# A change to a kernel

A Trainium2 kernel in raw Bass. Each change is traced through the code before it is run; then its result is given, and at the end why.

## The inputs

From the reference program:

~~~python
D_MODEL = 1024
BATCH = 1
SEQ = 256
DEPTH = 2
HEAD_DIM = 64
SWA_Q_HEADS = 8
SWA_KV_HEADS = 2
SWA_G = SWA_Q_HEADS // SWA_KV_HEADS
DSA_Q_HEADS = 8
DSA_KV_HEADS = 1
DSA_G = DSA_Q_HEADS // DSA_KV_HEADS
IDX_HEADS = 8
IDX_DIM = 32
TOPK_MAX = 256
WINDOW = 128
BLOCK = 128
ROPE_THETA = 10000.0
PLE_DIM = 256
MIX_WIDTH = (SWA_Q_HEADS + DSA_Q_HEADS) * HEAD_DIM
D_FF = -(-(8 * D_MODEL) // (3 * 256)) * 256
DN_ALPHA = (2 * DEPTH) ** 0.25
DN_BETA = (8 * DEPTH) ** -0.25
LN_EPS = 1e-5
NEG = -1e30
IN_SIZES = (SWA_Q_HEADS * HEAD_DIM, SWA_KV_HEADS * HEAD_DIM, SWA_KV_HEADS * HEAD_DIM,
            DSA_Q_HEADS * HEAD_DIM, DSA_KV_HEADS * HEAD_DIM, DSA_KV_HEADS * HEAD_DIM,
            IDX_HEADS * IDX_DIM, IDX_DIM, IDX_HEADS)
IN_COLS = sum(IN_SIZES)
MEM_LEN = 256
MLA_HEADS = 8
MLA_NOPE = 64
MLA_ROPE = 32
MLA_V = 64
MLA_Q_RANK = 384
MLA_KV_RANK = 256
ROPE_BASE = 10000.0
NSA_HEADS = 8
NSA_KV_HEADS = 2
NSA_GROUP = NSA_HEADS // NSA_KV_HEADS
NSA_DH = 64
def setup_inputs(seed=0):
    out = dict(first_inputs(seed))
    for name, value in second_inputs(seed + 1).items():
        if name != "x":
            out[name + "_2"] = value
    return out
def setup_inputs(seed=0):
    import zlib
    import numpy as np
    out = dict(_drawn_inputs(seed))
    spreads = {}
    factors = {'attn_sinks': 8.0,
     'idx_k_g': 7.342,
     'idx_k_b': 8.0,
     'ln_in_g_2': 2.711,
     'ln_mem_g_2': 8.0,
     'ln_mem_b_2': 5.586,
     'mla_cq_g_2': 8.0,
     'mla_ckv_g_2': 8.0,
     'nsa_pe_k_2': 8.0,
     'nsa_w1_k_2': 3.11,
     'nsa_b1_k_2': 8.0,
     'nsa_w2_k_2': 3.294,
     'nsa_pe_v_2': 8.0,
     'nsa_b1_v_2': 8.0,
     'ffn_conv_b_2': 6.466}
    for name, (base, spread) in spreads.items():
        noise = np.random.default_rng([zlib.crc32(name.encode()), seed]).standard_normal(out[name].shape)
        drawn = base * np.exp(spread * noise) if base else spread * noise
        out[name] = __import__('jax').numpy.asarray(drawn.astype(out[name].dtype))
    for name, factor in factors.items():
        out[name] = (out[name] * factor).astype(out[name].dtype)
    return out
~~~

## The kernel

This version passes the check below. Parts that the changes do not touch are left out, as marked.

~~~python
from contextlib import ExitStack
import math
import numpy as np
import concourse.bass as bass
from concourse import mybir
F32 = mybir.dt.float32
F32R = mybir.dt.float32r
I32 = mybir.dt.int32
ALU = mybir.AluOpType
ACT = mybir.ActivationFunctionType
AX = mybir.AxisListType
P = 128
S = 256
NT = S // P
D = 1024
KD = D // P
L = 2
TC = 256
FF = 2816
FS = FF // TC
H = 8
DH = 64
# ... lines 23 to 31 left out
IN1_ORDER = (6, 5, 3, 4, 0, 1, 2)
CQ, CKV, KR, NQ, KC, KSL, VSL, KWN, VWN, GL, IN2 = 0, 384, 640, 672, 1184, 1440, 1568, 1696, 1824, 1952, 1976
QR, KVR = 384, 256
# ... lines 35 to 40 stand in the diff
def constants():
# ... lines 42 to 57 left out
    out = {
        "ident": np.eye(P), "causal": causal, "band": band, "alibi": alibi.reshape(P, H * S),
        "cmpbias": cmp.reshape(P, NT * H * (NC + 1)), "valid": valid,
# ... lines 61 to 66 stand in the diff
        return a.rearrange("(k p) n -> p k n", p=P)
    def ffn(block, l, gate, up, down):
# ... lines 69 to 74 left out
        for s in range(1, FS):
# ... lines 76 to 85 stand in the diff
            tiles.append(((1, "pg", l, k), rows(w["w_pg"][l])[:, :, k * TC:(k + 1) * TC]))
        gu = rows(w["w_gu"][l])
        ffn(1, l, gu[:, :, 0:FF], gu[:, :, FF:2 * FF], rows(w["w_down"][l]))
    for l in range(L):
        for k in range(8):
            tiles.append(((2, "in", l, k), rows(w["w_in_2"][l])[:, :, k * TC:min((k + 1) * TC, IN2)]))
        for k in range(2):
            tiles.append(((2, "uq", l, k), rows(w["mla_w_uq_2"][l])[:, :, k * 384:(k + 1) * 384]))
# ... lines 94 to 101 stand in the diff
        ffn(2, l, up[:, :, FF:2 * FF], up[:, :, 0:FF], rows(w["ffn_w_down_2"][l]))
    return tiles, {key: c for c, (key, _) in enumerate(tiles)}
# ... lines 104 to 116 left out
def build(nc, w, c, out):
# ... lines 118 to 123 stand in the diff
        def sb(name, shape, dt=F32):
            return ctx.enter_context(nc.sbuf_tensor(name, [P] + shape, dt))
        def sem(name):
            return ctx.enter_context(nc.semaphore(name))
        with nc.sbuf_tensor("raw", [P, NL, 2048], F32) as raw:
            pass
        wlo = sb("wlo", [NL, 2048], F32R)
        whi = sb("whi", [NW, 2048], F32R)
        xtok = sb("xtok", [NT, D])
        sy = sb("sy", [2, 2048])
        xhi = sb("xhi", [KD, S], F32R)
        xlo = sb("xlo", [KD, S], F32R)
        gb = sb("gb", [2, D])
        r1 = sb("r1", [4096])
        r2 = sb("r2", [4608])
# ... lines 139 to 144 stand in the diff
        band = sb("band", [S])
# ... lines 146 to 167 left out
        memhi = sb("memhi", [KD, S], F32R)
        memlo = sb("memlo", [KD, S], F32R)
# ... lines 170 to 187 left out
        psw = ctx.enter_context(nc.psum_tensor("psw", [P, 4, 512], F32))
        psa = ctx.enter_context(nc.psum_tensor("psa", [P, 4, 512], F32))
# ... lines 190 to 192 left out
        tile_done = sem("tile_done")
# ... lines 194 to 199 left out
        gb_loaded = sem("gb_loaded")
# ... lines 201 to 210 left out
        x_ready = sem("x_ready")
        act_turned = sem("act_turned")
        act_hi = sem("act_hi")
        act_ready = sem("act_ready")
# ... lines 215 to 236 left out
        o_ready = sem("o_ready")
# ... lines 238 to 243 left out
        mem_loaded = sem("mem_loaded")
# ... lines 245 to 268 left out
        cmp_turned = sem("cmp_turned")
# ... lines 270 to 276 stand in the diff
        xexp_done = sem("xexp_done")
# ... lines 278 to 282 left out
        prow = r3[:, 0:5 * P].rearrange("p (j c) -> p j c", j=5)
# ... lines 284 to 290 stand in the diff
        proj1 = r1[:, 0:NT * IN1].rearrange("p (t c) -> p t c", t=NT)
        roped = r2[:, 0:NT * 13 * P].rearrange("p (t c) -> p t c", t=NT)
        omix = r2[:, 0:NT * D].rearrange("p (t c) -> p t c", t=NT)
        headT = r3[:, 0:13 * S].rearrange("p (b s) -> p b s", b=13)
# ... lines 295 to 301 stand in the diff
        proj2 = r1[:, 0:NT * IN2].rearrange("p (t c) -> p t c", t=NT)
        qm = r2[:, 0:NT * H * MD].rearrange("p (t c) -> p t c", t=NT)
# ... lines 304 to 320 left out
        xkT = r1[:, 0:2048].rearrange("p (k s) -> p k s", k=KD)
        xvt = r1[:, 2048:4096].rearrange("p (t d) -> p t d", t=NT)
# ... lines 323 to 329 left out
        def tile_view(buf, n, i):
            ap = tiles[i][1]
            kt, cols = ap.shape[1], ap.shape[2]
            return buf[:, i % n, 0:kt * cols].rearrange("p (k c) -> p k c", k=kt)
# ... lines 334 to 336 left out
        def bank2(ps, b):
# ... lines 338 to 374 stand in the diff
        last_tiles = []
        for l in range(L):
# ... lines 377 to 385 stand in the diff
        const_dmas = [(causal[:], c["causal"]), (band[:], c["band"])]
        for l in range(L):
# ... lines 388 to 414 left out
        block = ctx.enter_context(nc.Block())
        @block.sync
        def _(sp):
            for t in range(NT):
                sp.dma_start(xtok[:, t, :], w["x"][0, t * P:(t + 1) * P, :]).then_inc(x_loaded, 16)
# ... lines 420 to 450 stand in the diff
                    for dst, src in angle_dmas:
                        sp.dma_start(dst, src).then_inc(angles_loaded, 16)
                if i >= 2:
                    for dst, src, loaded in small[0:8]:
# ... lines 455 to 460 stand in the diff
                i = ti[key]
                if i in pool_tiles:
                    pe.wait_ge(lo_pool, sum(1 for x in pool_tiles if x <= i))
                else:
                    pe.wait_ge(lo_ready, i + 1 - sum(1 for x in pool_tiles if x <= i))
                return tile_view(whi, NW, ti[key]), tile_view(wlo, NL, ti[key])
            def product(o, lh, ll, rh, rl, first, last):
                pe.matmul(o, lh, rh, start=first, stop=False)
                pe.matmul(o, lh, rl, start=False, stop=False)
                return pe.matmul(o, ll, rh, start=False, stop=last)
            def by_tokens(key, outs, ah, al, ready=None):
                wh, wl = take(key)
                kt = wh.shape[1]
                for t in range(NT):
                    for k in range(kt):
                        if ready is not None and t == 0 and k % 2 == 0:
                            pe.wait_ge(act_ready, 4 * turn[ready] + k // 2 + 1)
                        tok = slice(t * P, (t + 1) * P)
                        ins = product(outs[t], ah[:, k, tok], al[:, k, tok], wh[:, k, :], wl[:, k, :],
                                      k == 0, k == kt - 1)
                    if key in part and t == 0:
                        ins.then_inc(part_done, 1)
                ins.then_inc(tile_done, 1)
            def by_features(key, bank, ah, al, ready=None):
                wh, wl = take(key)
                kt = wh.shape[1]
                for ch in range(TC // P):
                    for k in range(kt):
                        if ready is not None and ch == 0 and k % 2 == 0:
                            pe.wait_ge(act_ready, 4 * turn[ready] + k // 2 + 1)
                        cols = slice(ch * P, (ch + 1) * P)
                        ins = product(bank[:, ch, :], wh[:, k, cols], wl[:, k, cols], ah[:, k, :], al[:, k, :],
                                      k == 0, k == kt - 1)
                ins.then_inc(tile_done, 1)
# ... lines 495 to 502 left out
            def norm_turns(key, ps, src=xtok):
                pe.wait_ge(x_ready, NT * (norms[key]["n"] + 1))
                turns(src, ps)
            def p_turns(l, bank):
                pe.wait_ge(p_loaded, 16 * (l + 1))
                for kk in range(2):
                    for t in range(NT):
# ... lines 510 to 515 stand in the diff
                for i in range(first, first + count + 2):
                    if i < first + count:
                        u, hf = divmod(i, 2)
                        kind, t = units[u][2:]
# ... lines 520 to 523 left out
                        for b in range(2):
                            for a in range(2):
                                h = a * 4 + hf * 2 + b
# ... lines 527 to 544 stand in the diff
                    if first <= i - 1 < first + count:
                        n = i - 1
                        u, hf = divmod(n, 2)
                        kind, t = units[u][2:]
# ... lines 549 to 587 left out
            for l in range(L):
                pe.wait_ge(p_ready, l + 1)
                wh, wl = take((1, "pp", l, 0))
                for k4 in range(4):
# ... lines 592 to 597 left out
                    ins.then_inc(pp_part if k4 < 3 else tile_done, 1)
                x_in = (1, "in", 0) if l == 0 else (1, "2", l - 1)
                norm_turns(x_in, psa)
                for q, k in enumerate(IN1_ORDER):
# ... lines 602 to 605 left out
                    cols = min(TC, IN1 - k * TC)
# ... lines 607 to 613 stand in the diff
# ... lines 614 to 658 left out
                for k in range(4):
                    bank = bank2(psw, k)
# ... lines 661 to 668 left out
            for l in range(L):
                x_in = (2, "in", 0) if l == 0 else (2, "3", l - 1)
                for k in range(8):
                    if k >= 4:
                        pe.wait_ge(proj2_ready, 8 * l + k - 3)
                    cols = min(TC, IN2 - k * TC)
# ... lines 675 to 685 stand in the diff
# ... lines 686 to 789 left out
                pe.wait_ge(o_ready, unit0(2, l) + 6)
                turns(omix, psw)
# ... lines 792 to 814 stand in the diff
                            ins = pe.matmul(psw[:, 2 * t + h // 2, (h % 2) * S:(h % 2 + 1) * S],
                                            xqT[:, 2 * h + kk, t * P:(t + 1) * P], xkT[:, 2 * h + kk, :],
# ... lines 817 to 842 left out
        def _(act):
            nxt = [0]
            def split(i):
                act.wait_ge(tile_loaded[i % NL], 16 * (i // NL + 1))
                if i >= NW:
                    act.wait_ge(tile_done, i - NW + 1)
                nc.scalar.activation(tile_flat(whi, NW, i), tile_flat(raw, NL, i), ACT.Copy).then_inc(hi_ready, 1)
            def serve(key):
                while nxt[0] <= min(ti[key] + NW, n_tiles - 1):
                    split(nxt[0])
                    nxt[0] += 1
            def turned_hi(key, ps, hi=xhi):
                for b in range(4):
                    act.wait_ge(act_turned, 4 * turn[key] + b + 1)
                    nc.scalar.activation(hi[:, 2 * b:2 * b + 2, :], bank2(ps, b), ACT.Copy).then_inc(act_hi, 1)
# ... lines 858 to 863 stand in the diff
                for i in range(first, first + count + 1):
                    if i < first + count:
                        u, hf = divmod(i, 2)
                        kind, t = units[u][2:]
# ... lines 868 to 873 left out
                        for b in range(2):
                            for a in range(2):
                                h = a * 4 + hf * 2 + b
                                ins = nc.scalar.activation(soft[:, u % 2, h, 0:nk], soft[:, u % 2, h, 0:nk], ACT.Exp,
# ... lines 878 to 883 stand in the diff
                            act.wait_ge(pt_done, m + 1)
                            if m >= 4:
# ... lines 886 to 891 stand in the diff
            split(2)
            nxt[0] = 3
            for l in range(L):
                for k4 in range(4):
                    if k4 < 3:
                        act.wait_ge(pp_part, 3 * l + k4 + 1)
                    else:
                        act.wait_ge(tile_done, ti[(1, "pp", l, 0)] + 1)
                    nc.scalar.activation(ple[:, :, k4 * TC:(k4 + 1) * TC], bank2(psw, k4),
                                         ACT.Copy).then_inc(pp_ready, 1)
# ... lines 902 to 906 left out
                for q, k in enumerate(IN1_ORDER):
                    cols = min(TC, IN1 - k * TC)
                    act.wait_ge(tile_done, ti[(1, "in", l, k)] + 1)
# ... lines 910 to 915 stand in the diff
                        nc.scalar.activation(pcol[:, j, 0:n], psa[:, 2 + j // 4, (j % 4) * P:(j % 4) * P + n], ACT.Copy)
# ... lines 917 to 941 left out
                for s in range(FS + 1):
                    f = FS * l + s
                    if s < FS:
# ... lines 945 to 947 left out
                        act.wait_ge(tile_done, ti[(1, "g", l, s)] + 1)
# ... lines 949 to 951 left out
                    if s == FS and l + 1 < L:
                        p_high(l + 1, 2 * ((l + 1) * FS % 2))
                    if s >= 1:
                        serve((1, "d", l, s - 1))
            for l in range(L):
                turned_hi((2, "in", 0) if l == 0 else (2, "3", l - 1), psw)
                for k in range(8):
                    cols = min(TC, IN2 - k * TC)
                    act.wait_ge(tile_done, ti[(2, "in", l, k)] + 1)
# ... lines 961 to 968 stand in the diff
# ... lines 969 to 975 left out
                for j in range(2):
                    act.wait_ge(tile_done, ti[(2, "uq", l, j)] + 1)
# ... lines 978 to 1005 left out
                for b in range(4):
                    act.wait_ge(mla_turned, 8 * l + b + 5)
                    nc.scalar.activation(mkT[0:MD, 2 * b:2 * b + 2, :], bank2(psa, b)[0:MD], ACT.Copy).then_inc(mla_ready, 1)
# ... lines 1009 to 1012 left out
                nc.scalar.activation(pcT, psa[:, 0, :].rearrange("p (j q) -> p j q", j=4), ACT.Copy).then_inc(cmp_pT, 1)
                attention(2, l)
# ... lines 1015 to 1033 stand in the diff
                    serve((2, "xq", l, k))
# ... lines 1035 to 1073 left out
        def _(dve):
# ... lines 1075 to 1080 left out
            def serve(key):
                while nxt[0] <= min(ti[key] + NW, n_tiles - 1):
                    if nxt[0] not in pool_tiles:
                        split(nxt[0])
                    nxt[0] += 1
            def norm(key, x, chunks, before=lambda t: None):
                nm = norms[key]
                for t in range(NT):
                    before(t)
                    dve.drain()
# ... lines 1091 to 1098 stand in the diff
                    dve.drain()
                    v.scalar_tensor_tensor(out=x[:, t, :], in0=x[:, t, :], scalar=rstd[:, t:t + 1],
                                           in1=nm["place"][:, 1, :], op0=ALU.mult, op1=ALU.add).then_inc(x_ready, 1)
            def half_stats(x, t):
                for half in range(2):
                    v.bn_stats(stats[:, t, half, :], x[:, t, half * 512:(half + 1) * 512])
            def turned_lo(key, ps, hi=xhi, lo=xlo):
                for b in range(4):
                    dve.wait_ge(act_hi, 4 * turn[key] + b + 1)
                    ks = slice(2 * b, 2 * b + 2)
                    v.tensor_tensor(lo[:, ks, :], bank2(ps, b), hi[:, ks, :].bitcast(F32),
                                    ALU.subtract).then_inc(act_ready, 1)
# ... lines 1111 to 1155 left out
            def residual_norm(keys, norm_key):
                def piece(k, ts, ps):
# ... lines 1158 to 1163 left out
                for k in range(3):
                    dve.wait_ge(tile_done, ti[keys[k]] + 1)
# ... lines 1166 to 1172 stand in the diff
                    piece(3, slice(t, t + 1), residual_banks(keys[3])[t].unsqueeze(1))
                norm(norm_key, xtok, 4, last)
            def ffn_norm(block, l, norm_key, join):
                key = (block, "d", l, FS - 1)
                def last(t):
                    if t == 0:
                        dve.wait_ge(part_done, part[key])
                    else:
                        dve.wait_ge(tile_done, ti[key] + 1)
# ... lines 1182 to 1234 left out
            for l in range(L):
# ... lines 1236 to 1241 left out
                for q, k in enumerate(IN1_ORDER):
# ... lines 1243 to 1267 left out
                    if q == 2:
                        for t in range(NT):
# ... lines 1270 to 1272 left out
                            rope(x, cos32[:, t, :], sin32[:, t, :], a, b, [
                                (roped[:, t, 10 * P:12 * P].rearrange("p (h d) -> p h d", h=8), lambda z: z[:, 0:8, :]),
# ... lines 1275 to 1280 stand in the diff
                            x = proj1[:, t, QB:QB + 576].rearrange("p (h d) -> p h d", h=9)
                            a = t1[:, 0:576].rearrange("p (h d) -> p h d", h=9)
                            b = t2[:, 0:576].rearrange("p (h d) -> p h d", h=9)
                            rope(x, cos64[:, t, :], sin64[:, t, :], a, b, [
                                (roped[:, t, 5 * P:9 * P].rearrange("p (r a d) -> p a r d", a=2, d=DH),
                                 lambda z: z[:, 0:8, :].rearrange("p (a r) d -> p a r d", a=2)),
                                (roped[:, t, 9 * P:10 * P].rearrange("p (h d) -> p h d", h=2),
                                 lambda z: z[:, 8:9, :].broadcast_to([P, 2, DH]))]).then_inc(qkb_roped, 1)
# ... lines 1289 to 1318 left out
                def finish(u, kind, t):
# ... lines 1320 to 1322 left out
                    v.reciprocal(rden[:, u % 2, :], den[:, u % 2, :])
# ... lines 1324 to 1330 stand in the diff
                turned_lo((1, "mix", l), psw)
# ... lines 1332 to 1375 left out
            for l in range(L):
                turned_lo((2, "in", 0) if l == 0 else (2, "3", l - 1), psw)
                for k in range(8):
                    serve((2, "in", l, k))
                    if k == 2:
# ... lines 1381 to 1401 left out
# ... lines 1402 to 1412 stand in the diff
                    v.tensor_copy(cT_hi[:, ks, :], ctmp[:, ks, :])
# ... lines 1414 to 1497 left out
                def finish2(u, kind, t):
# ... lines 1499 to 1505 stand in the diff
                        return
# ... lines 1507 to 1510 left out
                    v.tensor_tensor(omix[:, t, 512:1024], omix[:, t, 512:1024], otmp[:], ALU.add).then_inc(o_ready, 1)
# ... lines 1512 to 1523 stand in the diff
                    dve.wait_ge(xs_done, NT * l + t + 1)
# ... lines 1525 to 1574 left out
        def _(pool):
            g = nc.gpsimd
            def norm_scale(key):
                for t in range(NT):
# ... lines 1579 to 1586 stand in the diff
                                        tile_flat(whi, NW, i).bitcast(F32), ALU.subtract).then_inc(lo_pool, 1)
# ... lines 1588 to 1590 left out
            pool.wait_ge(tables_ready, 1)
# ... lines 1592 to 1597 stand in the diff
                t2 = pt[:, 2:4, :].rearrange("p a b -> p (a b)")[:, 384:1024].rearrange("p (h d) -> p h d", h=10)
                for t in range(NT):
# ... lines 1600 to 1606 left out
                                    t2[:, 0:8, :].rearrange("p (a r) d -> p a r d", a=2), ALU.add)
# ... lines 1608 to 1613 stand in the diff
                if l == L - 1:
                    norm_scale((2, "in", 0))
                low_parts(ti[(1, "d", l, FS - 1)])
# ... lines 1617 to 1624 stand in the diff
# ... lines 1625 to 1627 left out
                for e in range(2):
# ... lines 1629 to 1635 stand in the diff
                low_parts(ti[(2, "d", l, FS - 1)])
# ... lines 1637 to 1660 left out
~~~

## The check

Each version is built for the chip and then run in the instruction-level simulator with its race detector on. The run must end, and the outputs must be finite and agree with the reference within bounds. A version can fail by a data race, a semaphore race, a deadlock, NaN or inf, wrong values, a read of memory that it has not written, or a refusal by the build. The simulator fills memory that was never written with NaN and refuses most reads of bytes that still belong to an earlier tile.

## Change 1, to the kernel above

~~~diff
--- before.py
+++ after.py
@@ -35,6 +35,8 @@
 NC = 15
 MD = 96
 KVW = 160
+SLOTS1 = (0, 1, 2, 3, 4, 5, 6, 7)
+SLOTS2 = (0, 1, 2, 4, 6, 7, 8, 10)
 NL = 5
 NW = 3
 SWA, DSA, SLC, WIN, MLA = "swa", "dsa", "slc", "win", "mla"
@@ -61,6 +63,8 @@
         "inv": np.broadcast_to(inv, (P, 32)), "mcos": np.cos(ang), "msin": np.sin(ang),
     }
     return {k: np.ascontiguousarray(v, dtype=np.float32) for k, v in out.items()}
+def during_attention(block, l):
+    return [(block - 1, 4 * l + k) for k in range(4)]
 def plan_tiles(w):
     tiles = []
     def rows(a):
@@ -76,10 +80,14 @@
             gu(s)
             d(s - 1)
         d(FS - 1)
+    def memory_tiles(block, l):
+        for lm, k in during_attention(block, l):
+            tiles.append(((2, "kv", lm, k), rows(w["xa_wkv_2"][lm])[:, :, k * TC:(k + 1) * TC]))
     for l in range(L):
         tiles.append(((1, "pp", l, 0), rows(w["w_pp"][l])))
         for k in IN1_ORDER:
             tiles.append(((1, "in", l, k), rows(w["w_in"][l])[:, :, k * TC:min((k + 1) * TC, IN1)]))
+        memory_tiles(1, l)
         for k in range(4):
             tiles.append(((1, "o", l, k), rows(w["w_o"][l])[:, :, k * TC:(k + 1) * TC]))
         for k in range(4):
@@ -94,8 +102,8 @@
         tiles.append(((2, "ukv", l, 0), rows(w["mla_w_ukv_2"][l])))
         tiles.append(((2, "w1", l, 0), rows(w["nsa_w1_k_2"][l])))
         tiles.append(((2, "w1", l, 1), rows(w["nsa_w1_v_2"][l])))
-        for name, key, n in (("out", "w_out_2", 4), ("kv", "xa_wkv_2", 8), ("xq", "xa_wq_2", 4),
-                             ("xo", "xa_wo_2", 4)):
+        memory_tiles(2, l)
+        for name, key, n in (("out", "w_out_2", 4), ("xq", "xa_wq_2", 4), ("xo", "xa_wo_2", 4)):
             for k in range(n):
                 tiles.append(((2, name, l, k), rows(w[key][l])[:, :, k * TC:(k + 1) * TC]))
         up = rows(w["ffn_w_up_2"][l])
@@ -118,6 +126,11 @@
     tiles, ti = plan_tiles(w)
     units, chunk0 = plan_units()
     n_tiles = len(tiles)
+    slots = {1: SLOTS1, 2: SLOTS2}
+    def memory_slot(block, l, step):
+        if step not in slots[block]:
+            return None
+        return 16 * (block - 1) + 8 * l + slots[block].index(step)
     def unit0(block, l):
         return next(u for u, x in enumerate(units) if x[0] == block and x[1] == l)
     with ExitStack() as ctx:
@@ -139,6 +152,7 @@
         r3 = sb("r3", [4096])
         rt = sb("rt", [2048])
         pt = sb("pt", [4, 512])
+        plo = sb("plo", [512], F32R)
         rr = sb("rr", [2560], F32R)
         ident = sb("ident", [P])
         causal = sb("causal", [S])
@@ -270,7 +284,10 @@
         cmp_pT = sem("cmp_pT")
         cmp_pv = sem("cmp_pv")
         cmp_o = sem("cmp_o")
-        kv_ready = sem("kv_ready")
+        kv_part = sem("kv_part")
+        kv_staged = sem("kv_staged")
+        kv_stored = sem("kv_stored")
+        kv_loaded = sem("kv_loaded")
         xq_ready = sem("xq_ready")
         xs_done = sem("xs_done")
         xmax_done = sem("xmax_done")
@@ -284,7 +301,7 @@
         angs = r3[:, 1024:1024 + 6 * NT * 32].rearrange("p (j c) -> p j c", j=6)
         iscore = r3[:, 13 * S:13 * S + NT * S].rearrange("p (t k) -> p t k", t=NT)
         dmask = r2[:, NT * 13 * P:NT * 13 * P + NT * S].rearrange("p (t k) -> p t k", t=NT)
-        memory = r2[:, 0:NT * D].rearrange("p (t d) -> p t d", t=NT)
+        memory = sy[:, 1, :].rearrange("p (t d) -> p t d", t=NT)
         gb2 = r3[:, 0:2 * D].rearrange("p (i d) -> p i d", i=2)
         gbm = r3[:, 2 * D:4 * D].rearrange("p (i d) -> p i d", i=2)
         soft = sy[:].rearrange("p b (h k) -> p b h k", h=H)
@@ -295,7 +312,9 @@
         relu = sy[:, 1, :].rearrange("p (h k) -> p h k", h=H)
         ple = rt[:].rearrange("p (t d) -> p t d", t=NT)
         ptok = pt[:, 0, :].rearrange("p (t d) -> p t d", t=NT)
-        pT_hi, pT_lo = memhi[:, 0:2, :], memlo[:, 0:2, :]
+        pT_hi = rr[:, 2048:2560].rearrange("p (k s) -> p k s", k=2)
+        pT_lo = plo[:].rearrange("p (k s) -> p k s", k=2)
+        stage = [r1[:, 3584:4096].rearrange("p (b c) -> p b c", b=2), gb[:, 1, 512:1024].rearrange("p (b c) -> p b c", b=2)]
         hidh = rr[:, 0:1024].rearrange("p (b c s) -> p b c s", b=2, c=2)
         hidl = rr[:, 1024:2048].rearrange("p (b c s) -> p b c s", b=2, c=2)
         alibi = rt[:].rearrange("p (h k) -> p h k", h=H)
@@ -338,37 +357,36 @@
             return ps[:, b, :].rearrange("p (t c) -> p t c", t=2)
         def residual_banks(key):
             k = key[3]
-            split_tile = k == 3 and key in part
-            return [bank2(psw, k)[:, 0, :], bank2(psa, 0)[:, 1, :] if split_tile else bank2(psw, k)[:, 1, :]]
+            return [bank2(psw, k)[:, 0, :], bank2(psa, 0)[:, 1, :] if k == 3 else bank2(psw, k)[:, 1, :]]
         def bc(ap, n):
             return ap.unsqueeze(1).broadcast_to([P, n, ap.shape[1]])
         def bci(ap, n):
             return ap.unsqueeze(2).broadcast_to([P, ap.shape[1], n])
         norms = {}
         def add_norm(key, g, b, place=gb):
-            norms[key] = dict(n=len(norms), g=g, b=b, place=place)
+            norms[key] = dict(n=len(norms), g=g, b=b, place=place, loads=sum("g" in x for x in norms.values()) + 1)
         add_norm((1, "in", 0), w["ln_in_g"], w["ln_in_b"])
+        norms[(2, "mem", 0)] = dict(n=1, place=gbm)
         for l in range(L):
             add_norm((1, "1", l), w["ln1_g"][l], w["ln1_b"][l])
             add_norm((1, "2", l), w["ln2_g"][l], w["ln2_b"][l])
         add_norm((2, "in", 0), w["ln_in_g_2"], w["ln_in_b_2"], gb2)
-        add_norm((2, "mem", 0), w["ln_mem_g_2"], w["ln_mem_b_2"], gbm)
         for l in range(L):
             add_norm((2, "1", l), w["ln1_g_2"][l], w["ln1_b_2"][l])
             add_norm((2, "2", l), w["ln2_g_2"][l], w["ln2_b_2"][l])
             add_norm((2, "3", l), w["ln3_g_2"][l], w["ln3_b_2"][l])
-        gb_before = {0: [(1, "in", 0)]}
+        gb_before = {0: (1, "in", 0)}
         for l in range(L):
-            gb_before[ti[(1, "in", l, IN1_ORDER[6])]] = [(1, "1", l)]
-            gb_before[ti[(1, "g", l, 2)]] = [(1, "2", l)]
-            gb_before[ti[(2, "kv", l, 1)]] = [(2, "1", l)]
-            gb_before[ti[(2, "xo", l, 0)]] = [(2, "2", l)]
-            gb_before[ti[(2, "g", l, 3)]] = [(2, "3", l)]
-        gb_before[ti[(1, "g", 1, 4)]] = [(2, "in", 0), (2, "mem", 0)]
-        turn_keys = [(1, "in", 0)]
+            gb_before[ti[(1, "in", l, IN1_ORDER[6])]] = (1, "1", l)
+            gb_before[ti[(1, "g", l, 2)]] = (1, "2", l)
+            gb_before[ti[(2, "xq", l, 1)]] = (2, "1", l)
+            gb_before[ti[(2, "xo", l, 0)]] = (2, "2", l)
+            gb_before[ti[(2, "g", l, 3)]] = (2, "3", l)
+        gb_before[ti[(1, "g", 1, 4)]] = (2, "in", 0)
+        turn_keys = [(1, "in", 0), (2, "mem", 0)]
         for l in range(L):
             turn_keys += [(1, "mix", l), (1, "1", l)] + ([(1, "2", l)] if l + 1 < L else [])
-        turn_keys += [(2, "in", 0), (2, "mem", 0)]
+        turn_keys += [(2, "in", 0)]
         for l in range(L):
             turn_keys += [(2, "mix", l), (2, "1", l), (2, "xa", l), (2, "2", l)] + ([(2, "3", l)] if l + 1 < L else [])
         turn = {key: e for e, key in enumerate(turn_keys)}
@@ -377,9 +395,11 @@
             last_tiles += [(1, "o", l, 3), (1, "d", l, FS - 1)]
         for l in range(L):
             last_tiles += [(2, "out", l, 3), (2, "xo", l, 3), (2, "d", l, FS - 1)]
-        part = {key: q + 1 for q, key in enumerate(x for x in last_tiles if x[1] != "out")}
-        pool_tiles = [1, 2] + [ti[key] + q for key in last_tiles if key[1] != "out" for q in (2, 3)]
-        pool_tiles = [i for i in pool_tiles if i < n_tiles]
+        part = {key: q + 1 for q, key in enumerate(last_tiles)}
+        pool_tiles = [1, 2] + [ti[key] + q for key in last_tiles for q in (2, 3)]
+        pool_tiles += [ti[(2, "kv", l, k)] + NW for l in range(L) for k in range(8)]
+        pool_tiles = sorted(i for i in pool_tiles if i < n_tiles)
+        kv_halves = nc.dram_tensor("kv_halves", (L * 8 * 2, P, TC), F32, kind="Internal").ap()
         angle_dmas = [(inv[:], c["inv"])]
         angle_dmas += [(pos_i[:, t:t + 1], w["positions"][0, t * P:(t + 1) * P].rearrange("(p o) -> p o", o=1))
                        for t in range(NT)]
@@ -420,31 +440,41 @@
             sp.dma_start(ident[:], c["ident"]).then_inc(ident_loaded, 16)
             def load_gb(key):
                 x = norms[key]
-                if x["place"] is not gb:
+                if x["place"] is gb2:
                     sp.wait_ge(x_ready, NT * (norms[(1, "1", 1)]["n"] + 1))
                 elif x["n"]:
-                    sp.wait_ge(x_ready, NT * x["n"])
+                    sp.wait_ge(x_ready, NT * max(z["n"] + 1 for z in norms.values() if z["place"] is gb and z["n"] < x["n"]))
                 sp.dma_start(x["place"][:, 0, :], x["g"].partition_broadcast(P)).then_inc(gb_loaded, 16)
                 sp.dma_start(x["place"][:, 1, :], x["b"].partition_broadcast(P)).then_inc(gb_loaded, 16)
             small = [(dst, src, consts_loaded) for dst, src in const_dmas]
             small += [(dst, src, params_loaded) for dst, src in param_dmas]
             for i in range(n_tiles):
-                for norm_key in gb_before.get(i, []):
-                    if tiles[i][0][1] == "kv":
-                        sp.wait_ge(o_ready, unit0(2, tiles[i][0][2]) + 6)
-                    load_gb(norm_key)
+                key = tiles[i][0]
+                if key[1] == "xq" and key[3] == 1:
+                    l = key[2]
+                    sp.wait_ge(o_ready, unit0(2, l) + 6)
+                    sp.wait_ge(kv_stored, 16 * 8 * (L + l + 1))
+                    load_gb(gb_before[i])
+                    mine = kv_halves[16 * l:16 * (l + 1)]
+                    sp.dma_start(xkT, mine[0:8].rearrange("n p s -> p n s")).then_inc(kv_loaded, 16)
+                    for t in range(NT):
+                        sp.dma_start(xvt[:, t, :].rearrange("p (k c) -> p k c", k=4),
+                                     mine[8 + t:16:2].rearrange("k p c -> p k c")).then_inc(kv_loaded, 16)
+                elif i in gb_before:
+                    load_gb(gb_before[i])
                 if i >= NL:
                     sp.wait_ge(tile_done, i - NL + 1)
-                key = tiles[i][0]
                 if key == (1, "d", 1, FS - 1):
                     sp.wait_ge(hid_ready, FS + 5)
                     sp.dma_start(rt[:], c["alibi"]).then_inc(alibi_loaded, 16)
-                if key == (1, "g", 1, 5):
+                if i == 2:
                     for t in range(NT):
                         sp.dma_start(memory[:, t, :], w["mem_2"][0, t * P:(t + 1) * P, :]).then_inc(mem_loaded, 16)
+                    for j, vec in enumerate((w["ln_mem_g_2"], w["ln_mem_b_2"])):
+                        sp.dma_start(gbm[:, j, :], vec.partition_broadcast(P)).then_inc(mem_loaded, 16)
                 if key[1] == "pp":
                     if key[2] >= 1:
-                        sp.wait_ge(x_ready, NT * 2 * key[2])
+                        sp.wait_ge(x_ready, NT * (norms[(1, "1", key[2] - 1)]["n"] + 1))
                     sp.dma_start(ptok, w["p"][key[2], 0].rearrange("(t p) d -> p t d", p=P)).then_inc(p_loaded, 16)
                 sp.dma_start(tile_view(raw, NL, i), tiles[i][1]).then_inc(tile_loaded[i % NL], 16)
                 if i == 0:
@@ -455,6 +485,7 @@
                         sp.dma_start(dst, src).then_inc(loaded, 16)
                     small = small[8:]
             sp.wait_ge(stored, 16 * NT)
+            sp.wait_ge(kv_stored, 16 * 16 * L)
         @block.tensor
         def _(pe):
             def take(key):
@@ -510,6 +541,23 @@
                         ins = pe.transpose(psw[:, bank, kk * S + t * P:kk * S + (t + 1) * P],
                                            ptok[:, t, kk * P:(kk + 1) * P], ident[:])
                 ins.then_inc(p_turned, 1)
+            def memory_half(n):
+                key, half = (2, "kv", n // 16, n // 2 % 8), n % 2
+                if half == 0:
+                    wh, wl = take(key)
+                else:
+                    wh, wl = tile_view(whi, NW, ti[key]), tile_view(wlo, NL, ti[key])
+                if n:
+                    pe.wait_ge(kv_staged, n)
+                piece = slice(half * P, (half + 1) * P)
+                for k in range(KD):
+                    if key[3] < 4:
+                        ins = product(psa[:, 3, 0:TC], wh[:, k, piece], wl[:, k, piece], memhi[:, k, :],
+                                      memlo[:, k, :], k == 0, k == KD - 1)
+                    else:
+                        ins = product(psa[:, 3, 0:TC], memhi[:, k, piece], memlo[:, k, piece], wh[:, k, :],
+                                      wl[:, k, :], k == 0, k == KD - 1)
+                ins.then_inc(tile_done if half else kv_part, 1)
             def attention(block, l, qT, kT, v, ready=lambda kind, t: None):
                 first = 2 * unit0(block, l)
                 count = 2 * sum(1 for x in units if x[0] == block and x[1] == l)
@@ -527,18 +575,21 @@
                                 ins = pe.matmul(psw[:, 2 * (i % 2) + a, b * S:b * S + nk],
                                                 qT(kind, h, t), kT(kind, h, nk), start=True, stop=True)
                         ins.then_inc(scores_done, 1)
+                    n = memory_slot(block, l, i - first)
+                    if n is not None:
+                        memory_half(n)
                     if i - 2 >= first:
                         n = i - 2
                         u, hf = divmod(n, 2)
                         kind, t = units[u][2:]
                         pe.wait_ge(pt_ready, chunk0[n + 1])
-                        if hf == 0 and u >= 2:
-                            pe.wait_ge(o_ready, u - 1)
+                        if hf == 0 and u >= 1:
+                            pe.wait_ge(o_ready, u)
                         blk = [(b, a, kb) for b in range(2) for a in range(2) for kb in range(t + 1)]
                         for q, (b, a, kb) in enumerate(blk):
                             h = a * 4 + hf * 2 + b
                             m = chunk0[n] + q // 4
-                            ins = pe.matmul(psa[:, 2 + u % 2, h * DH:(h + 1) * DH],
+                            ins = pe.matmul(psa[:, 2, h * DH:(h + 1) * DH],
                                             pt[:, m % 4, (q % 4) * P:(q % 4 + 1) * P], v(kind, h, kb),
                                             start=(kb == 0), stop=(kb == t))
                         ins.then_inc(pv_done, 1)
@@ -607,7 +658,10 @@
                     bank = bank2(psw, q % 4)
                     by_tokens((1, "in", l, k), [bank[:, t, 0:cols] for t in range(NT)], xhi, xlo,
                               x_in if q == 0 else None)
+                    if l == 0 and q == 5:
+                        norm_turns((2, "mem", 0), psa, memory)
                 if l == 0:
+                    pe.wait_ge(act_ready, 4 * (turn[(2, "mem", 0)] + 1))
                     pe.wait_ge(params_loaded, 16 * n_param_dmas)
                     for j, n in enumerate(param_rows):
                         ins = pe.transpose(psa[:, 2 + j // 4, (j % 4) * P:(j % 4) * P + n], prow[0:n, j, :],
@@ -675,11 +729,7 @@
                     bank = bank2(psw, k % 4)
                     by_tokens((2, "in", l, k), [bank[:, t, 0:cols] for t in range(NT)], xhi, xlo,
                               x_in if k == 0 else None)
-                    if l == 0 and k == 5:
-                        norm_turns((2, "mem", 0), psa, memory)
                 pe.wait_ge(c_normed, l + 1)
-                if l == 0:
-                    pe.wait_ge(act_ready, 4 * (turn[(2, "mem", 0)] + 1))
                 for b in range(3):
                     for kk in range(2 if b < 2 else 1):
                         for t in range(NT):
@@ -792,23 +842,11 @@
                 for k in range(4):
                     by_tokens((2, "out", l, k), residual_banks((2, "out", l, k)), xhi, xlo,
                               (2, "mix", l) if k == 0 else None)
-                def memory_product(k):
-                    if k >= 4:
-                        pe.wait_ge(kv_ready, 8 * l + k - 3)
-                    bank = bank2(psa, k % 4)
-                    if k < 4:
-                        by_features((2, "kv", l, k), bank, memhi, memlo)
-                    else:
-                        by_tokens((2, "kv", l, k), [bank[:, t, :] for t in range(NT)], memhi, memlo)
-                for k in range(2):
-                    memory_product(k)
-                norm_turns((2, "1", l), psw)
-                for k in range(2, 8):
-                    memory_product(k)
+                norm_turns((2, "1", l), psa)
                 for k in range(4):
                     by_features((2, "xq", l, k), bank2(psw, k), xhi, xlo, (2, "1", l) if k == 0 else None)
                 pe.wait_ge(xq_ready, 4 * (l + 1))
-                pe.wait_ge(kv_ready, 8 * (l + 1))
+                pe.wait_ge(kv_loaded, 48 * (l + 1))
                 for t in range(NT):
                     for h in range(4):
                         for kk in range(2):
@@ -858,6 +896,16 @@
             def p_high(l, bank):
                 act.wait_ge(p_turned, l + 1)
                 nc.scalar.activation(pT_hi, bank2(psw, bank), ACT.Copy).then_inc(p_hi, 1)
+            def memory_store(n, place):
+                if n % 2:
+                    act.wait_ge(tile_done, ti[(2, "kv", n // 16, n // 2 % 8)] + 1)
+                else:
+                    act.wait_ge(kv_part, n // 2 + 1)
+                if n >= 2:
+                    act.wait_ge(kv_stored, 16 * (n - 1))
+                nc.scalar.activation(place, psa[:, 3, 0:TC], ACT.Copy).then_inc(kv_staged, 1)
+                act.wait_ge(kv_staged, n + 1)
+                act.dma_start(kv_halves[n], place).then_inc(kv_stored, 16)
             def attention(block, l):
                 first = 2 * unit0(block, l)
                 count = 2 * sum(1 for x in units if x[0] == block and x[1] == l)
@@ -878,6 +926,9 @@
                                                            bias=nmx[:, u % 2, h:h + 1], scale=1.0,
                                                            accum_out=den[:, u % 2, h:h + 1])
                         ins.then_inc(exp_done, 1)
+                    half = memory_slot(block, l, i - first)
+                    if half is not None:
+                        memory_store(half, stage[block - 1][:, half % 2, :])
                     if i - 1 >= first:
                         n = i - 1
                         for m in range(chunk0[n], chunk0[n + 1]):
@@ -886,6 +937,8 @@
                                 owner = max(x for x in range(len(chunk0) - 1) if chunk0[x] <= m - 4)
                                 act.wait_ge(pv_done, owner + 1)
                             nc.scalar.activation(pt[:, m % 4, :], psa[:, m % 2, :], ACT.Copy).then_inc(pt_ready, 1)
+                    if half is not None and half % 2:
+                        serve((2, "kv", half // 16, half // 2 % 8))
             split(0)
             p_high(0, 0)
             split(1)
@@ -910,6 +963,8 @@
                     nc.scalar.activation(proj1[:, :, k * TC:k * TC + cols], bank2(psw, q % 4)[:, :, 0:cols],
                                          ACT.Copy).then_inc(proj_ready, 1)
                     serve((1, "in", l, k))
+                    if l == 0 and q == 5:
+                        turned_hi((2, "mem", 0), psa, memhi)
                 if l == 0:
                     act.wait_ge(params_turned, 1)
                     for j, n in enumerate(param_rows):
@@ -961,8 +1016,6 @@
                     nc.scalar.activation(proj2[:, :, k * TC:k * TC + cols], bank2(psw, k % 4)[:, :, 0:cols],
                                          ACT.Copy).then_inc(proj2_ready, 1)
                     serve((2, "in", l, k))
-                    if l == 0 and k == 5:
-                        turned_hi((2, "mem", 0), psa, memhi)
                 for b in range(3):
                     act.wait_ge(c_turned, 3 * l + b + 1)
                     for kk in range(2 if b < 2 else 1):
@@ -1015,19 +1068,7 @@
                 turned_hi((2, "mix", l), psw)
                 for k in range(4):
                     serve((2, "out", l, k))
-                def memory_evac(k):
-                    act.wait_ge(tile_done, ti[(2, "kv", l, k)] + 1)
-                    if k < 4:
-                        nc.scalar.activation(xkT[:, 2 * k:2 * k + 2, :], bank2(psa, k % 4), ACT.Copy).then_inc(kv_ready, 1)
-                    else:
-                        nc.scalar.activation(xvt[:, :, (k - 4) * TC:(k - 3) * TC], bank2(psa, k % 4),
-                                             ACT.Copy).then_inc(kv_ready, 1)
-                    serve((2, "kv", l, k))
-                for k in range(2):
-                    memory_evac(k)
-                turned_hi((2, "1", l), psw)
-                for k in range(2, 8):
-                    memory_evac(k)
+                turned_hi((2, "1", l), psa)
                 for k in range(4):
                     act.wait_ge(tile_done, ti[(2, "xq", l, k)] + 1)
                     nc.scalar.activation(xqT[:, 2 * k:2 * k + 2, :], bank2(psw, k), ACT.Copy).then_inc(xq_ready, 1)
@@ -1091,8 +1132,8 @@
                     v.bn_aggr(meanvar[:, t, :], stats[:, t, 0:chunks, :])
                     dve.drain()
                     v.tensor_scalar(vare[:, t:t + 1], meanvar[:, t, 1:2], LN_EPS, None, ALU.add).then_inc(ln_var, 1)
-                    if t == 0:
-                        dve.wait_ge(gb_loaded, 32 * (nm["n"] + 1))
+                    if t == 0 and "loads" in nm:
+                        dve.wait_ge(gb_loaded, 32 * nm["loads"])
                     v.scalar_tensor_tensor(out=x[:, t, :], in0=x[:, t, :], scalar=meanvar[:, t, 0:1],
                                            in1=nm["place"][:, 0, :], op0=ALU.subtract, op1=ALU.mult)
                     dve.wait_ge(ln_rstd, NT * nm["n"] + t + 1)
@@ -1166,7 +1207,7 @@
                     piece(k, slice(0, NT), bank2(psw, k))
                     serve(keys[k])
                 def last(t):
-                    if t == 0 and keys[3] in part:
+                    if t == 0:
                         dve.wait_ge(part_done, part[keys[3]])
                     else:
                         dve.wait_ge(tile_done, ti[keys[3]] + 1)
@@ -1275,6 +1316,11 @@
                                 (roped[:, t, 12 * P:13 * P].rearrange("p (h d) -> p h d", h=4),
                                  lambda z: z[:, 8:9, :].broadcast_to([P, 4, 32]))]).then_inc(qki_roped, 1)
                             dve.drain()
+                    if l == 0 and q == 3:
+                        dve.wait_ge(mem_loaded, 16 * (NT + 2))
+                        norm((2, "mem", 0), memory, 2, lambda t: half_stats(memory, t))
+                    if l == 0 and q == 5:
+                        turned_lo((2, "mem", 0), psa, memhi, memlo)
                     if q == 4:
                         dve.wait_ge(proj_ready, 7 * l + 4)
                         for t in range(NT):
@@ -1324,7 +1370,7 @@
                     dve.drain()
                     c0 = 0 if kind == SWA else H * DH
                     v.tensor_tensor(omix[:, t, c0:c0 + H * DH].rearrange("p (h d) -> p h d", h=H),
-                                    psa[:, 2 + u % 2, :].rearrange("p (h d) -> p h d", h=H),
+                                    psa[:, 2, :].rearrange("p (h d) -> p h d", h=H),
                                     bci(rden[:, u % 2, :], DH), ALU.mult).then_inc(o_ready, 1)
                 sc = DH ** -0.5
                 attention(1, l, mask, {SWA: sc, DSA: sc}, finish, top)
@@ -1402,11 +1448,6 @@
                         dve.drain()
                         v.tensor_tensor(krope[:, :, 0:16], tm[0], tm[1], ALU.subtract)
                         v.tensor_tensor(krope[:, :, 16:32], tm[2], tm[3], ALU.add)
-                    if l == 0 and k == 3:
-                        dve.wait_ge(mem_loaded, 16 * NT)
-                        norm((2, "mem", 0), memory, 2, lambda t: half_stats(memory, t))
-                    if l == 0 and k == 5:
-                        turned_lo((2, "mem", 0), psa, memhi, memlo)
                 for b in range(3):
                     dve.wait_ge(c_v, 3 * l + b + 1)
                     ks = slice(2 * b, min(2 * b + 2, 5))
@@ -1499,7 +1540,7 @@
                     rd = rden[:, u % 2, :]
                     v.reciprocal(rd, den[:, u % 2, :])
                     dve.drain()
-                    ps = psa[:, 2 + u % 2, :].rearrange("p (h d) -> p h d", h=H)
+                    ps = psa[:, 2, :].rearrange("p (h d) -> p h d", h=H)
                     if kind == MLA:
                         v.tensor_tensor(omix[:, t, 0:512].rearrange("p (h d) -> p h d", h=H), ps, bci(rd, DH),
                                         ALU.mult).then_inc(o_ready, 1)
@@ -1512,12 +1553,8 @@
                 attention(2, l, mask2, {SLC: DH ** -0.5, WIN: DH ** -0.5, MLA: MD ** -0.5}, finish2)
                 turned_lo((2, "mix", l), psw)
                 residual_norm([(2, "out", l, k) for k in range(4)], (2, "1", l))
+                turned_lo((2, "1", l), psa)
                 serve((2, "out", l, 3))
-                for k in range(2):
-                    serve((2, "kv", l, k))
-                turned_lo((2, "1", l), psw)
-                for k in range(2, 8):
-                    serve((2, "kv", l, k))
                 for k in range(4):
                     serve((2, "xq", l, k))
                 for t in range(NT):
@@ -1579,8 +1616,8 @@
                     pool.wait_ge(ln_var, NT * norms[key]["n"] + t + 1)
                     g.tensor_tensor(rstd[:, t:t + 1], vare[:, t:t + 1], mhalf[:, t:t + 1],
                                     ALU.pow).then_inc(ln_rstd, 1)
-            def low_parts(c):
-                for i in (c + 2, c + 3):
+            def low_parts(c, after=(2, 3)):
+                for i in [c + q for q in after]:
                     if i < n_tiles:
                         pool.wait_ge(hi_ready, i + 1)
                         g.tensor_tensor(tile_flat(wlo, NL, i), tile_flat(raw, NL, i),
@@ -1592,6 +1629,8 @@
             for l in range(L):
                 pool.wait_ge(ki_var, l + 1)
                 g.tensor_tensor(rstd[:, 0:NT], vare[:, 0:NT], mhalf[:, 0:NT], ALU.pow).then_inc(ki_rstd, 1)
+                if l == 0:
+                    norm_scale((2, "mem", 0))
                 pool.wait_ge(proj_ready, 7 * (l + 1))
                 pool.wait_ge(p_ready, l + 1)
                 t1 = pt[:, 1:3, :].rearrange("p a b -> p (a b)")[:, 0:640].rearrange("p (h d) -> p h d", h=10)
@@ -1608,6 +1647,8 @@
                     g.tensor_tensor(roped[:, t, 4 * P:5 * P].rearrange("p (h d) -> p h d", h=2),
                                     t1[:, 8:10, :], t2[:, 8:10, :], ALU.add).then_inc(qka_roped, 1)
                     pool.drain()
+                for lm, k in during_attention(1, l):
+                    low_parts(ti[(2, "kv", lm, k)], (NW,))
                 norm_scale((1, "1", l))
                 low_parts(ti[(1, "o", l, 3)])
                 norm_scale((1, "2", l))
@@ -1617,8 +1658,6 @@
             for l in range(L):
                 pool.wait_ge(c_var, l + 1)
                 g.tensor_tensor(rstdc[:], varc[:], mhalf[:], ALU.pow).then_inc(c_rstd, 1)
-                if l == 0:
-                    norm_scale((2, "mem", 0))
                 pool.wait_ge(proj2_ready, 8 * l + 5)
                 for t in range(NT):
                     ins = g.tensor_copy(nqp[:, t, :].rearrange("p (r g d) -> p g r d", r=4, g=2),
@@ -1629,7 +1668,10 @@
                     ins = g.tensor_copy(kdup[:, :, :, e, :],
                                         proj2[:, :, KC:KC + 256].rearrange("p t (q d) -> p t q d", q=4))
                 ins.then_inc(kd_ready, 1)
+                for lm, k in during_attention(2, l):
+                    low_parts(ti[(2, "kv", lm, k)], (NW,))
                 norm_scale((2, "1", l))
+                low_parts(ti[(2, "out", l, 3)])
                 norm_scale((2, "2", l))
                 low_parts(ti[(2, "xo", l, 3)])
                 norm_scale((2, "3", l))
~~~

### Trace

1. The diff, in order.
- `SLOTS1`, `SLOTS2`, `during_attention`, `memory_slot`: kv tiles move into the attentions; 32 halves are numbered n = 0..31.
- `plan_tiles`: four kv tiles after `in` (block 1) and after `w1` (block 2).
- `plo` adds 2 KiB; `pT_hi` goes to `rr[2048:2560]`; `memory` to `sy[:, 1]`; `stage` is `r1[3584:4096]` and `gb[:, 1, 512:1024]`.
- Semaphores: `kv_ready` goes; `kv_part`, `kv_staged`, `kv_stored`, `kv_loaded` come.
- Norms and turns: memory becomes n=1 and turn 1; gb loads, `part` and `pool_tiles` are recounted.
- DRAM `kv_halves`; SP reloads `xkT` and `xvt` from it.
- PE: `memory_half` in psa bank 3, PV in bank 2 only. ACT: `memory_store`. DVE and Pool: matching moves.
- `residual_banks`: k == 3 always uses psa bank 0 for t=1; turns of (2,"1") go to psa.

2. Numbering. Block 1, l=0 gives n=0..7, l=1 gives 8..15; block 2 gives 16..23 and 24..31. The key is `(2, "kv", n // 16, n // 2 % 8)`: n=0 is (0,0), n=15 is (0,7), n=16 is (1,0), n=31 is (1,7). `during_attention(2, 1)` gives (1, 4..7), in the same order. SLOTS1 reaches step 7 of 8 and SLOTS2 step 10 of 12. All slots are visited.

3. Are weight halves available? Tile kv0 has its low part from DVE's serve of the previous tile plus 3, which covers kv0..kv2. Pool does kv_k+3: kv3, then o0, o1, o2 (or out0..out2). ACT's `serve((2, "kv", ...))` after each odd half splits kv_k+3, and it has already waited `tile_done` for kv_k. DVE's serve of o0 skips the pool tiles and does o3. For out3, Pool does +2 and +3 (xq1, xq2), xq0 comes from serve(out1), and xq3 from serve(xq0). Pool's order rises, so the `lo_pool` counts agree. The lines placing DVE's serve of ("w1", l, 1) before its attention are left out.

4. Memory norm. SP loads four DMAs at i == 2, and DVE waits `16 * (NT + 2)` = 64. Pool runs `norm_scale((2, "mem", 0))` after `ki_rstd`, with thresholds NT*1+t+1. PE waits `x_ready` 4 and turns into psa; ACT and DVE follow at q == 5 with turn 1. PE then waits `act_ready` 8 before the parameter transposes. gbm is `r3[2048:4096]`; headT reaches 3328 but is filled from transposes that follow. Any use of `sy[:, 1]` by DVE scratch at this time would be in lines left out.

5. The x_ready waits. `(1, "1", 0)` is n=2 and waits on the last gb norm, n=0, so 2. The `pp` wait for l=1 becomes NT*3 = 6, past (1,"1",0). The loads counts skip memory and stay consecutive. This closes.

6. PSUM. Bank 3 receives n only after `pe.wait_ge(kv_staged, n)`, so the previous half has been copied out. PV of unit u starts after `o_ready` u, so bank 2 has been read. Could that tighter wait close a cycle? PE issues scores 2u+2 before PV of step 2u, and finish(u-1) needs `pv_done` of 2u-1, issued one trip earlier. The DVE loop that places `finish` is left out; it is harmless unless DVE takes scores 2u+3 first. Before n=0 and n=16, bank 3's earlier readers sit partly in omitted lines.

7. `residual_banks` for out: t=1 of k=3 goes to psa bank 0, whose attention chunks are done before o_ready unit0+6. DVE waits `part_done`, then `tile_done`. Turns into psa wait for x_ready, hence for DVE's reads. `xq` into psw follows the act_ready waits. This closes.

8. Store chain. ACT writes `place`, waits `kv_staged` n+1, and issues the DMA. Is `act.wait_ge(kv_stored, 16 * (n - 1))` sound? At n=2 the wait is 16 while DMAs 0 and 1 may both be in flight on one semaphore. The Trainium skill's DMA page says increments of a later DMA can fill the count for an earlier one, so this wait does not strictly prove DMA n-2 landed. The original kernel has a like shape: the gb loads for (1,"2",1) and then for (2,"in",0) go out on one queue, both past the same x_ready wait, while the norm waits on the earlier count of `gb_loaded`. That shows the check can tolerate it but does not make it safe. It stays possible.

9. What does the block 1 stage overlap? proj1 has IN1 = 1704 columns, 2*1704 = 3408 < 3584, so the stage is clear of it. proj2 is `r1[:, 0:NT * IN2]` = 2*1976 = 3952 > 3584. Columns 3584..3951 are t=1, c=1608..1975, written by ACT at k=6 (3512..3767) and k=7 (3768..3951) of (2,"in",0).

10. Who has waited for the stores that read that stage? Block 1's last ones are n=14, reading `r1[3584:3840]`, and n=15, reading `r1[3840:4096]`. `kv_stored` is a new name, so its every use is in the diff: at n=15 ACT waits 16*14 = 224, covering stores 0..13. The next ACT wait is at n=16, 16*15, inside block 2's attention, after proj2 is written. SP's waits are at ("xq", l, 1), 16*24 or 16*32, and at the end. None comes between stores 14 and 15 and the proj2 writes.

11. Could another path order them? ACT issues the DMAs and later the writes, but the DMA page gives completion only through the semaphore; issue from the same engine orders nothing about the DMA's read. `tile_done`, `hi_ready` and `x_ready` carry nothing about the stores. In time, a whole FFN lies between, so the values would survive, but DMA reads of `r1[3584:3952]` and ACT's writes there have no ordering edge.

12. The gb stage: its readers, the bias of (1,"2",1) or (2,"3",0), precede ACT's write through the x_ready and turn chain. `load_gb` of (2,"1",l) follows `kv_stored` 16*8*(L+l+1) = 384 or 512, all issued stores. The xkT and xvt reloads follow the same wait and `o_ready`. PE waits `kv_loaded` 48*(l+1). These close; the author guarded this stage but not the one in r1.

13. Space: `plo` adds 2 KiB. Large printed buffers sum to about 208.5 KiB, with many small ones unseen, so the total cannot be formed. `pT_hi` and `pT_lo` keep F32R; their users in block 1 need only disjointness from hidh and hidl, which end at 2048.

14. Weighing. The ordering gap of steps 9 to 11 exists on every schedule and rests only on printed lines: stores 14 and 15 read r1 while nothing stops proj2's k=6 and k=7 writes. The shared count of step 8 ranks second. The forecast is a data race on `r1[3584:3952]`; the doubt is whether the detector sees two accesses so far apart in time.

Verdict before the run: it fails with a data race (chance of passing: 27 in 100).

### Result

The version failed with a semaphore race.

~~~text
SemaphoreRace: Activation (I-12566) waits for semaphore $189 kv_stored >= 16, which can be met by Activation (I-12542) (incremented it to 16) and also by Activation (I-12552) (incremented it to 32): on hardware the wait may pass after either.
~~~

## Trying a fix

Step 8: I-12566 is n=2's `kv_stored >= 16`; I-12542 and I-12552 are stores 0 and 1. Waiting `16 * n` before each DMA leaves one store in flight and still covers store n-2 before reuse. Steps 9 to 11 need a 256 wait before `proj2`; no message confirms that gap yet.

~~~diff
--- before.py
+++ after.py
@@ -902,8 +902,8 @@
                 else:
                     act.wait_ge(kv_part, n // 2 + 1)
-                if n >= 2:
-                    act.wait_ge(kv_stored, 16 * (n - 1))
                 nc.scalar.activation(place, psa[:, 3, 0:TC], ACT.Copy).then_inc(kv_staged, 1)
                 act.wait_ge(kv_staged, n + 1)
+                if n:
+                    act.wait_ge(kv_stored, 16 * n)
                 act.dma_start(kv_halves[n], place).then_inc(kv_stored, 16)
             def attention(block, l):
@@ -1010,4 +1010,6 @@
                         serve((1, "d", l, s - 1))
             for l in range(L):
+                if l == 0:
+                    act.wait_ge(kv_stored, 16 * 8 * L)
                 turned_hi((2, "in", 0) if l == 0 else (2, "3", l - 1), psw)
                 for k in range(8):
~~~

Every ACT wait on `kv_stored` now counts all stores issued so far, so no second store can meet it. SP's waits for 384 and 512 stay exact: store 24 is issued only after ACT saw 384. The 256 wait orders stores 14 and 15 before `proj2`. No deadlock arises, since each awaited store is already issued. The risk is a fault the first one hid, in the memory norm or bank 3, whose neighbours are partly left out. Chance of passing: 62 in 100.

The patched version passed the check.

The pass confirms that `kv_stored` no longer draws the message; the patched version was not run on a chip. It cures the fault. It gives up having two stores in flight, while the two stage halves still let ACT copy one as the other is stored. No run tested the 256 wait before block 2 alone, so its need is unproven here. The `gb_loaded` count that step 8 describes is left as it was.

## Why change 1 failed

The rule is from the DMA page of the Trainium skill: the engines of a DMA finish independently, so a count proves an earlier DMA done only if no uncounted increment can stand in for one of its own. An increment is safe when it is ordered after the wait, or after the increments that the wait counted. Here it was ordered after neither.

Before the change no DMA was involved: ACT copied PSUM straight into `xkT` and `xvt`, and `kv_ready` counted those copies.

A chip could be harmed: 16 can be reached while part of store 0 is still reading, and that half would then be overwritten (not run).

The trace in hindsight. Step 8 found the place, quoted the wait and even cited the right page, then talked itself down to "possible" through the `gb_loaded` comparison. That the check accepts one shared count does not show that it accepts another. The trace never established what lets the `gb_loaded` case pass, and the shape is not alike. If, as the `gu(s)` and `d(s - 1)` calls suggest, each slice has three tiles, SP issues the loads for (2,"in",0) only after `tile_done` has covered tile (1,"g",1,2). SP queued that tile behind the counted gb loads. By the DMA page of the Trainium skill, its increment on each DMA engine lands after that engine's earlier writes, so the uncounted increments come after the counted ones. The body of `gu(s)` is left out, so this rests partly on lines that are not printed. The comparison should have carried no weight.

For this wait the printed code was enough: nothing makes store 1 wait for store 0, and the n=2 wait asks for 16 of a possible 32. That holds on every schedule and is met long before block 2. Step 14 ranked it second all the same, so the verdict had the failure right but named a data race on `r1` where the run reported a semaphore race on `kv_stored`.

Step 10 read 224 at n=15 as "covering stores 0..13", which step 8 had already put in doubt.

The gap of steps 9 to 11, stores 14 and 15 against the `proj2` writes to `r1`, is a separate fault. No run shows it in the failing version. The patched version does not have it: ACT waits for 256, all sixteen stores of block 1, before block 2.

To carry over. When a change adds a rotation of DMAs over two buffers, check each wait that guards reuse for increments on its semaphore that it does not count. Each of them must be ordered after the wait, or after the increments that the wait counted. Counting every DMA issued so far, in a wait on the issuing engine, or giving each buffer its own semaphore are two ways to get there. If an uncounted DMA can be in flight together with a counted one, the count does not prove the counted one done.
